# A change to a kernel

A Trainium2 kernel in Tile. Each change is traced through the code before it is run; then its result is given, and at the end why.

## The inputs

From the reference program:

~~~python
D_MODEL = 1024
BATCH = 1
SEQ = 1024
DEPTH = 1
DEC_BATCH = 8
DEC_SEQ = 4
PAST_LEN = 2048
PAGE_SIZE = 128
DN_HEADS = 4
DN_DK = 128
DN_DV = 128
CONV_W = 4
DN_CHUNK = 64
DN_QK = DN_HEADS * DN_DK
DN_V = DN_HEADS * DN_DV
CONV_DIM = 2 * DN_QK + DN_V
SW_GROUPS = ((128, 1), (512, 4), (2048, 16))
SW_HEADS = 4
SW_DH = 64
SW_W = SW_HEADS * SW_DH
SW_BLOCK = 128
IN_SIZES = (DN_QK, DN_QK, DN_V, DN_HEADS, DN_HEADS, DN_V) + (SW_W,) * (3 * len(SW_GROUPS))
IN_DIM = sum(IN_SIZES)
MIX_OUT = DN_V + SW_W
MEM_LEN = 256
MEM_HEADS = 4
MEM_DH = D_MODEL // MEM_HEADS
PEER_HEADS = 8
PEER_NKEYS = 128
PEER_N = PEER_NKEYS * PEER_NKEYS
PEER_DQ = 256
PEER_DHALF = PEER_DQ // 2
PEER_TOPK = 16
PEER_BLOCK = 128
NORM_EPS = 1e-6
kernel_name = 'hymba_deltanet_dilated_peer_step'
F32 = jnp.float32
~~~

The reference program's inputs, by name, type and shape:

~~~text
x_prompt: float32 [1, 1024, 1024]
x_sample: float32 [8, 4, 1024]
state_delta: float32 [1, 8, 4, 128, 128]
state_conv: float32 [1, 8, 3, 1536]
cache_win1: float32 [1, 8, 128, 2, 4, 64]
cache_win2: float32 [1, 8, 512, 2, 4, 64]
cache_win3: float32 [1, 8, 2048, 2, 4, 64]
cache_mem_kv: float32 [1, 8, 256, 2, 4, 256]
mem_prompt: float32 [1, 256, 1024]
g_mix: float32 [1, 1024]
w_in: float32 [1, 1024, 4360]
conv_w: float32 [1, 4, 1536]
a_log: float32 [1, 4]
dt_bias: float32 [1, 4]
g_onorm: float32 [1, 128]
w_out: float32 [1, 768, 1024]
g_memq: float32 [1, 1024]
g_memkv: float32 [1, 1024]
w_mq: float32 [1, 1024, 1024]
w_mkv: float32 [1, 1024, 2048]
w_mo: float32 [1, 1024, 1024]
g_ffn: float32 [1, 1024]
w_pq: float32 [1, 1024, 2048]
sub_keys: float32 [1, 8, 2, 128, 128]
expert_u: float32 [1, 16384, 1024]
expert_v: float32 [1, 16384, 1024]
g_final: float32 [1024]
~~~

## The kernel

This version passes the check below. Parts that the changes do not touch are left out, as marked.

~~~python
from contextlib import ExitStack
import numpy as np
import concourse.bacc as bacc
import concourse.bass as bass
import concourse.tile as tile
from concourse import bass_utils, mybir
from concourse._compat import with_exitstack
F32 = mybir.dt.float32
F32R = mybir.dt.float32r
BF16 = mybir.dt.bfloat16
I32 = mybir.dt.int32
U32 = mybir.dt.uint32
AF = mybir.ActivationFunctionType
ALU = mybir.AluOpType
AX = mybir.AxisListType
PSUM = bass.MemoryType.PSUM
DRAM = bass.MemoryType.DRAM
P = 128
D = 1024
KD = 8
NE = 16384
UT = 16
UG = 8
PACE = (5, 12)
NDT = 7
NTM = 5
SEQ = 1024
NS = 32
NB = 8
TD = 4
GROUPS = ((0, 256), (256, 384), (640, 384))
NMAX = 384 + NS
# ... lines 33 to 39 stand in the diff
DILS = (1, 4, 16)
WBS = (128, 512, 2048)
LEVELS = (1, 2, 4, 8, 16, 32, 64)
CF_PARTS = (("ident", 128), ("tri", 128), ("mean", 1), ("triS", 32),
            ("sameS", 32), ("sel4", 32), ("ones", 1),
            ("eps", 2), ("tok", 4), ("indb", 8), ("selh", 256))
CB_PARTS = (("bm", 256), ("iota16", 16), ("iota", 128), ("wm", 768), ("wmS", 480), ("lvl", 896), ("capT", 128), ("capN", 128), ("capTS", 32), ("capNS", 32), ("hh", 128))
def _offsets(parts):
    out, o = {}, 0
    for n, w in parts:
        out[n] = (o, w)
        o += w
    return out, o
CF_OFF, CF_N = _offsets(CF_PARTS)
CB_OFF, CB_N = _offsets(CB_PARTS)
def const_arrays():
# ... lines 56 to 64 left out
    cf("ident")[:] = np.eye(P)
# ... lines 66 to 70 left out
    same = (s[:, None] // TD) == (s[None, :] // TD)
# ... lines 72 to 75 left out
    cb("bm")[:] = ((s[None, :] // TD) == np.arange(NB)[:, None]).reshape(1, -1)
# ... lines 77 to 79 left out
    L = GROUPS[SG][1]
# ... lines 81 to 86 left out
    cf("indb")[:NS] = (s[:, None] // TD) == np.arange(NB)[None, :]
    cb("hh")[:] = ((i[:, None] // NS) % 2) == (i[None, :] // DH)
    for p in range(2):
        cf("selh")[:4, p * P:(p + 1) * P] = np.arange(4)[:, None] == (2 * p + i[None, :] // DH)
# ... lines 91 to 97 left out
    t = tok % TD
# ... lines 99 to 101 left out
    wmS[:, 0, P:] = np.where((ns // TD == tok // TD) & (ns <= tok), 0.0, NEG)
# ... lines 103 to 105 left out
    for n, w in enumerate(LEVELS):
        big = (q // (2 * w)) == (k // (2 * w))
        small = (q // w) == (k // w)
        lvl[:, n * P:(n + 1) * P] = big & ~small
    return f, b
class Kern:
    def __init__(self, ctx, tc, I, O):
        self.tc, self.nc, self.I, self.O = tc, tc.nc, I, O
        self.const = ctx.enter_context(tc.tile_pool(name="const", bufs=1))
        self.sb = ctx.enter_context(tc.tile_pool(name="sb", bufs=1))
        self.ps = ctx.enter_context(tc.tile_pool(name="ps", bufs=1, space=PSUM))
        self.dr = ctx.enter_context(tc.tile_pool(name="dr", bufs=1, space=DRAM))
        self.uid = 0
        self.turn = 0
    def t(self, shape, tag, bufs, dt=F32):
        self.uid += 1
        return self.sb.tile(list(shape), dt, tag=tag, name=f"{tag}_{self.uid}", bufs=bufs)
    def p(self, shape, tag="ps", dt=F32):
        self.uid += 1
        bufs = {"ps": 2, "tp": 2, "po": 1, "dl": 3}[tag]
        return self.ps.tile(list(shape), dt, tag=tag, name=f"{tag}_{self.uid}", bufs=bufs)
    def tmp(self, shape=(P, 4, P), dt=F32):
        if int(np.prod(shape[1:])) <= P:
            return self.t(shape, "tms", 5, dt)
        return self.t(shape, "tmp", NTM, dt)
    def dtmp(self, shape=(P, 4, P), dt=F32):
        return self.t(shape, "dtm", NDT, dt)
    def small(self, shape, dt=F32):
        return self.t(shape, "small", 6, dt)
# ... lines 135 to 141 left out
        nc, I = self.nc, self.I
# ... lines 143 to 146 left out
        self.C = {n: cf[:, o:o + w] for n, (o, w) in CF_OFF.items()}
        cb = self.const.tile([P, CB_N], BF16, name="cb")
        nc.gpsimd.dma_start(cb, I["cb"])
        self.CB = {n: cb[:, o:o + w] for n, (o, w) in CB_OFF.items()}
        identb = self.const.tile([P, P], BF16, name="identb")
        nc.vector.tensor_copy(identb, self.C["ident"])
# ... lines 153 to 197 left out
        nc.scalar.activation(r, q, AF.Sqrt, bias=self.C["eps"][:, :1])
# ... lines 199 to 207 left out
    def mem_kv(self):
        nc, I, O = self.nc, self.I, self.O
# ... lines 210 to 238 left out
        nc, I = self.nc, self.I
        t0, L = GROUPS[gi]
# ... lines 241 to 244 left out
        nc, I = self.nc, self.I
# ... lines 246 to 256 left out
            nc.tensor.transpose(q[:, b], ab[:, b * P:(b + 1) * P], self.C["ident"][:8, :8])
        nc.vector.tensor_copy(x[:, :nb], q[:, :nb])
        if gi == SG:
            nc.tensor.transpose(q[:NS, nb], ab[:, L:], self.C["ident"][:8, :8])
# ... lines 261 to 271 left out
        nc.scalar.activation(e, e, AF.Exp, scale=-1.0)
        nc.scalar.activation(e, e, AF.Ln, bias=1.0)
# ... lines 274 to 295 left out
    def delta_in(self, gi, L, n, h, a, stc, ncv, qk_all, vz_all, vzs, ssp):
        nc, C = self.nc, self.C
        nb = L // P
        smp = gi == SG
# ... lines 300 to 320 left out
            nc.tensor.transpose(vp[:m, b], vT[:, b * P:b * P + m], C["ident"])
# ... lines 322 to 331 left out
    def delta_l2(self, gi, L, n, qk, ssp):
        nc, C = self.nc, self.C
        nb = L // P
        smp = gi == SG
        ss = self.small((P, 2, 4, 4))
        for c, sc, bi in ((0, 128.0, 1), (1, 1.0, 0)):
# ... lines 338 to 347 left out
                    nc.tensor.matmul(rb[:, b * P:(b + 1) * P], ss[:, c, h, b:b + 1].to_broadcast([P, P]), C["ident"], start=True, stop=True)
                if smp:
                    nc.tensor.matmul(rb[:, L:], ss[:NS, c, h, nb:nb + 1].to_broadcast([NS, P]), C["ident"][:NS, :NS], start=True, stop=True)
                nc.vector.tensor_tensor(qk[:, c, h, :n], qk[:, c, h, :n], rb, op=ALU.mult)
    def delta_core(self, m, kT, qT, g, beta, tri, capT, capN, nlev):
        nc, C = self.nc, self.C
# ... lines 354 to 378 left out
        L = gN
# ... lines 380 to 390 left out
        ident = C["ident"][:m, :m]
# ... lines 392 to 398 left out
        for l in range(1, nlev):
            last = l == nlev - 1
# ... lines 401 to 427 left out
            nc.tensor.transpose(kp[:m, h, :], kT[:, h, :], self.C["ident"])
# ... lines 429 to 431 left out
    def out_norm(self, m, o, zg, dst):
        nc, C = self.nc, self.C
# ... lines 434 to 441 left out
        tp = self.p((P, 4, m), "dl")
        for h in range(4):
            nc.tensor.transpose(tp[:, h], on[:m, h], C["ident"][:m, :m])
        nc.scalar.activation(dst, tp, AF.Copy)
    def delta_block(self, b, qk, vz, gb, oT):
        nc, C, S = self.nc, self.C, self.S
# ... lines 448 to 451 left out
        dl = self.dsm((P, 4))
# ... lines 453 to 474 left out
        for h in range(4):
            nc.vector.scalar_tensor_tensor(S[:, h], S[:, h], dl[:, h:h + 1], q3[:, h], op0=ALU.mult, op1=ALU.add)
        os = self.dtmp()
        nc.scalar.activation(os, q2, AF.Copy)
        self.out_norm(P, os, vz[:, b, :, P:], oT[:, 0:4, bs])
    def delta_sample(self, L, qk, vzs, gb, oT):
        nc, C, I, O = self.nc, self.C, self.I, self.O
# ... lines 482 to 484 left out
        gc, eg, rl, qg, aT, Dt = self.delta_core(m, kT, qT, g, gb[:m, 3, 1], C["triS"][:m], self.CB["capTS"][:m], self.CB["capNS"][:m], 2)
        q1 = self.p((P, 4), "dl")
        nc.tensor.matmul(q1[:m], C["sameS"][:m], g, start=True, stop=True)
        ek = self.dsm((P, 4))
        nc.vector.tensor_tensor(ek[:m], q1[:m], gc[:m], op=ALU.subtract)
        nc.scalar.activation(ek[:m], ek[:m], AF.Exp)
        gi = self.dsm((P, 4, NB))
        nc.vector.tensor_tensor(gi[:m], g[:, :, None].to_broadcast([m, 4, NB]), C["indb"][:m, None, :].to_broadcast([m, 4, NB]), op=ALU.mult)
        q2 = self.p((P, 4, NB), "dl")
        nc.tensor.matmul(q2, C["ones"][:m].to_broadcast([m, P]), gi[:m], start=True, stop=True)
        dl = self.dsm((P, 4, NB))
        nc.scalar.activation(dl, q2, AF.Exp)
        kd = self.keys_decayed(m, kT, ek)
        bm = self.CB["bm"].rearrange("p (b t) -> p b t", b=NB)
        on = self.dtmp()
        for h in range(4):
            s = self.t((P, NB, P), "zz", 2)
            nc.sync.dma_start(s, I["state_delta"][h])
            kq = self.dtmp((P, 2, NB, NS))
            for i, src in enumerate((kT, qg)):
                nc.vector.tensor_tensor(kq[:, i], src[:, h, None, :].to_broadcast([P, NB, NS]), bm, op=ALU.mult)
            r = self.p((P, 3, P), "dl")
            for b in range(NB):
                nc.tensor.matmul(r[:m, 0], kq[:, 0, b], s[:, b], start=b == 0, stop=b == NB - 1)
            x = self.dtmp((P, 2, P))
            us = x[:, 1]
            nc.vector.scalar_tensor_tensor(x[:m, 0], r[:m, 0], eg[:m, h:h + 1], vzs[:m, 0, h], op0=ALU.mult, op1=ALU.subtract)
# ... lines 512 to 517 left out
            for b4 in range(2):
                bs = slice(4 * b4, 4 * b4 + 4)
                kb = self.dtmp()
                nc.vector.tensor_tensor(kb[:m], kd[:m, h:h + 1].to_broadcast([m, 4, P]), C["indb"][:m, bs, None].to_broadcast([m, 4, P]), op=ALU.mult)
                sp = self.p((P, 4, P), "dl")
                for b in range(4):
                    nc.tensor.matmul(sp[:, b], kb[:m, b], us[:m], start=True, stop=True)
                nc.vector.tensor_tensor(s[:, bs], s[:, bs], dl[:, h, bs, None].to_broadcast([P, 4, P]), op=ALU.mult)
                nc.vector.tensor_tensor(s[:, bs], s[:, bs], sp, op=ALU.add)
            nc.sync.dma_start(O["s_delta"][h], s)
        self.out_norm(m, on, vzs[:m, 1], oT[:, 0:4, L:L + NS])
    def win_proj(self, g, gi, L, n, a):
        nc = self.nc
        t0 = GROUPS[gi][0]
        smp = gi == SG
        w = self.wtile("w_in", 8 + 3 * g)
        wq = [self.t((P, n), "wq", 2) for _ in range(2)]
        for c in range(2):
            q = self.proj_T(w, c, a, n)
            if g == 2:
                nc.scalar.activation(wq[c][:, :L].rearrange("p (s i c) -> p i s c", s=4, c=4),
                                     q[:, :L].rearrange("p (i s c) -> p i s c", s=4, c=4), AF.Copy, scale=0.125)
                if smp:
                    nc.scalar.activation(wq[c][:, L:], q[:, L:], AF.Copy, scale=0.125)
            else:
                nc.scalar.activation(wq[c], q, AF.Copy, scale=0.125)
        w = self.wtile("w_in", 9 + 3 * g)
        kt = [self.t((P, SEQ), "wk", 2) for _ in range(2)]
        vt = [self.t((P, 12, P), "wv", 2) for _ in range(2)]
        k0, v0 = (P, 1) if g == 0 else (t0, 4 * gi)
        if gi > 0:
            for c in range(2):
                cs = slice(c * P, (c + 1) * P)
                if g == 0:
                    nc.sync.dma_start(kt[c][:, :P], self.hk[:, c])
                    nc.sync.dma_start(vt[c][:, 0], self.hv[:, cs])
                else:
                    nc.sync.dma_start(kt[c][:, :t0], self.kscr[g][:, c, :t0])
                    for j in range(gi):
# ... lines 557 to 562 stand in the diff
            if smp:
                nc.scalar.activation(ks[:, c, :], q[:, L:], AF.Copy)
        w = self.wtile("w_in", 10 + 3 * g)
        nb, lq = (L // P, P) if g == 0 else (4, L // 4)
        for b in range(nb):
            q = self.p((P, 256))
            if g == 2:
                ap = self.t((P, KD, lq), "zz", 2)
                nc.scalar.activation(ap.rearrange("p k (i c) -> p k i c", c=4),
                                     a[:, :, :L].rearrange("p k (i c) -> p k i c", c=16)[:, :, :, 4 * b:4 * b + 4], AF.Copy)
            for k in range(KD):
                lh = ap[:, k, :] if g == 2 else a[:, k, b * P:(b + 1) * P] if g == 0 else a[:, k, b:L:4]
                nc.tensor.matmul(q[:lq], lh, w[:, k, :], start=k == 0, stop=k == KD - 1)
            for c in range(2):
# ... lines 577 to 587 stand in the diff
            cs = slice(c * P, (c + 1) * P)
            if gi == 2:
                continue
            if g == 0:
                nc.sync.dma_start(self.hk[:, c], kt[c][:, k0 + L - P:k0 + L])
                nc.sync.dma_start(self.hv[:, cs], vt[c][:, v0 + nb - 1])
# ... lines 594 to 600 stand in the diff
        for c in range(2):
            cs = slice(c * P, (c + 1) * P)
            if g == 0:
                nc.sync.dma_start(O["p_wk0"][:, c], kt[c][:, L:L + P])
                nc.sync.dma_start(O["p_wv0"][:, cs], vt[c][:, L // P])
            elif g == 1:
                nc.sync.dma_start(O["p_wk1"][:, c], kt[c][:, 512:])
                ov = O["p_wv1"][:, cs].rearrange("(i r) c -> i r c", r=4)
                nc.sync.dma_start(ov[:32], vt[c][64:96, 4:8])
                nc.sync.dma_start(ov[32:], vt[c][:96, 8:12])
            else:
                nc.sync.dma_start(O["p_wk2"][:, c], kt[c])
                for j in range(3):
                    r = GROUPS[j][1] // 4
                    nc.sync.dma_start(O[f"p_wv2{j}"][:, :, cs], vt[c][:r, 4 * j:4 * j + 4])
    @staticmethod
# ... lines 617 to 636 left out
    def win_prompt(self, g, gi, L, wq, kt, vt, oT, run):
        nc, C = self.nc, self.C
        t0 = GROUPS[gi][0]
        wm = self.CB["wm"][:, g * 256:(g + 1) * 256]
# ... lines 641 to 643 left out
        for pr in range(2):
            po = self.p((P, nb, lq), "po")
            for hh in range(2):
                h = 2 * pr + hh
                hs = slice(hh * DH, (hh + 1) * DH)
                for bs in self.win_blocks(g, gi, nb):
# ... lines 650 to 657 left out
                    for j, b in enumerate(bs):
                        if g == 0:
                            q, k = wq[pr][hs, b * P:(b + 1) * P], kt[pr][hs, (b + 2) * P - nk:(b + 2) * P]
                        elif g == 1:
                            q, k = wq[pr][hs, b:L:4], kt[pr][hs, b:t0 + L:4]
                        else:
                            q = wq[pr][hs, b * lq:(b + 1) * lq]
                            k = kt[pr][hs, :t0 + L].rearrange("p (i c) -> p i c", c=16)[:, :, 4 * b:4 * b + 4]
                        nc.tensor.matmul(s[:lq, j, :], q, k, start=True, stop=False)
                        nc.tensor.matmul(s[:lq, j, :], self.identb[:, :lq], msk, start=False, stop=True)
                    nc.vector.tensor_reduce(ml[:lq, 0, bs[0]:bs[0] + m, h], s[:lq], axis=AX.X, op=ALU.max, negate=True)
                    e = self.tmp((P, m, nk))
                    for j, b in enumerate(bs):
                        nc.scalar.activation(e[:lq, j, :], s[:lq, j, :], AF.Exp, bias=ml[:lq, 0, b, h:h + 1],
                                             accum_out=ml[:lq, 1, b, h:h + 1])
                    for j, b in enumerate(bs):
# ... lines 674 to 678 left out
                        tp = self.p((P, nch, lq), "tp")
                        pt = self.tmp((P, nch, lq))
                        o = 0
                        for c, (vi, r) in enumerate(chunks):
                            nc.tensor.transpose(tp[:r, c, :], e[:lq, j, o:o + r], C["ident"][:lq, :lq])
                            o += r
                        r0 = chunks[0][1]
                        if nch > 1 and chunks[1][1] != r0:
                            nc.scalar.activation(pt[:r0, 0], tp[:r0, 0], AF.Copy)
                            nc.scalar.activation(pt[:chunks[1][1], 1:], tp[:chunks[1][1], 1:], AF.Copy)
                        else:
                            nc.scalar.activation(pt[:r0], tp[:r0], AF.Copy)
                        for c, (vi, r) in enumerate(chunks):
                            nc.tensor.matmul(po[hs, b, :], vt[pr][:r, vi, hs], pt[:r, c, :],
                                             start=c == 0, stop=c == nch - 1)
            ou = oT[:, 4 + pr, :L] if g == 0 else self.tmp((P, L))
            nc.scalar.activation(self.tokview(ou, g), self.blkview(po.rearrange("p b q -> p (b q)"), g), AF.Copy)
            ous.append(ou)
        self.win_merge(g, L, ml, ous, oT, run)
    def win_merge(self, g, L, ml, ous, oT, run):
        nc, C = self.nc, self.C
        nb, lq = (L // P, P) if g == 0 else (4, L // 4)
        new = []
        for i in range(2):
            dst = self.t((4, L), "mls", 4)
            q = self.p((4, nb, lq))
            for b in range(nb):
                nc.tensor.transpose(q[:, b, :], ml[:lq, i, b, :], C["ident"][:lq, :lq])
            nc.scalar.activation(self.tokview(dst, g), self.blkview(q.rearrange("p b q -> p (b q)"), g), AF.Copy)
            new.append(dst)
        if g == 0:
            run.extend(new)
            return
        M, l = run
        m1, l1 = new
        w = self.tmp((4, 2, L)) if L <= 256 else None
        ws = [w[:, 0], w[:, 1]] if w is not None else [self.tmp((4, L)) for _ in range(2)]
        nc.vector.tensor_tensor(ws[1], M, m1, op=ALU.min)
        nc.vector.tensor_tensor(ws[0], ws[1], M, op=ALU.subtract)
        if g == 1:
            nc.scalar.activation(M, ws[1], AF.Copy)
        nc.vector.tensor_tensor(ws[1], ws[1], m1, op=ALU.subtract)
        for x in ws:
            nc.scalar.activation(x, x, AF.Exp)
        nc.vector.tensor_tensor(l, l, ws[0], op=ALU.mult)
        nc.vector.tensor_tensor(l1, l1, ws[1], op=ALU.mult)
        nc.vector.tensor_tensor(l, l, l1, op=ALU.add)
        if g == 2:
            nc.vector.reciprocal(l, l)
            for x in ws:
                nc.vector.tensor_tensor(x, x, l, op=ALU.mult)
        for pr in range(2):
            o = oT[:, 4 + pr, :L]
            for x, d in zip(ws, (o, ous[pr])):
                q = self.p((P, L))
                nc.tensor.matmul(q, C["selh"][:4, pr * P:(pr + 1) * P], x, start=True, stop=True)
                nc.vector.tensor_tensor(d, d, q, op=ALU.mult)
            nc.vector.tensor_tensor(o, o, ous[pr], op=ALU.add)
    def diag(self, pr, t8, srcs):
        nc = self.nc
        z = self.tmp((P, 8, 64))
        nc.gpsimd.memset(z, 0.0)
        zf = z.rearrange("p t c -> p (t c)")
        for rows, hh, src in srcs:
            o = hh * NS + 8 * t8
            nc.vector.tensor_copy(zf[rows, o:o + 65 * 7 + 1:65], src[:, 8 * t8:8 * t8 + 8])
        return z
    def diag_b(self, srcs):
        nc = self.nc
        z = self.tmp((P, NB, 64))
        nc.gpsimd.memset(z, 0.0)
        for rows, hh, src in srcs:
# ... lines 751 to 759 stand in the diff
            q = wq[pr][:, L:]
            srcs = [(hsl[hh], hh, q[hsl[hh]]) for hh in range(2)]
            if g == 0:
                kk = self.t((P, NB, P), "zz", 2)
                nc.sync.dma_start(kk, I["ck0"][pr])
                z = self.diag_b(srcs)
                for b in range(NB):
                    nc.tensor.matmul(s[rows, :P], z[:, b], kk[:, b], start=b == 0, stop=False, skip_group_check=True)
            else:
                for t8 in range(4):
                    kk = self.t((P, 8, P), "zz", 2)
                    nc.sync.dma_start(kk, I[f"ck{g}"][pr, t8])
                    z = self.diag(pr, t8, srcs)
                    for t in range(8):
                        nc.tensor.matmul(s[rows, :P], z[:, t], kk[:, t], start=False, stop=False, skip_group_check=True)
            qd = self.tmp((P, 64))
            nc.gpsimd.memset(qd, 0.0)
            for hh in range(2):
                nc.vector.tensor_copy(qd[hsl[hh], hh * NS:(hh + 1) * NS], q[hsl[hh]])
# ... lines 779 to 834 stand in the diff
        for c in range(2):
            nc.tensor.transpose(tp[:NS, c, :], ks[:, c, :], C["ident"])
        nc.scalar.activation(kr[:NS], tp[:NS], AF.Copy)
        w = WBS[g]
# ... lines 839 to 845 stand in the diff
            step = 256
            for b in range(NB):
                for r in range(0, w - TD, step):
                    e = min(r + step, w - TD)
                    yield self.O[f"s_win{g}"][b, r:e], self.I[f"cache_win{g}"][b, r + TD:e + TD]
    def copy_after(self, ins, count=4):
        for _ in range(count):
            c = next(self.copies, None)
            if c is not None:
                with self.tc.issue_after(ins):
                    self.nc.sync.dma_start(*c)
    def add_proj(self, name, kn, src, n, h):
        nc = self.nc
        for i in range(4):
            w = self.t((P, KD, 256), "w", 2)
            nc.sync.dma_start(w[:, :kn], self.I[name][i])
            for c in range(2):
                d = h[:, 2 * i + c, :n]
                nc.vector.tensor_tensor(d, d, self.proj_T(w, c, src, n, kn), op=ALU.add)
    def mem_attn(self, gi, L, n, a, h):
        nc, C, I = self.nc, self.C, self.I
        nb = L // P
        mq = self.big((P, KD, NMAX))
        for i in range(4):
            w = self.wtile("w_mq", i)
            for c in range(2):
                nc.scalar.activation(mq[:, 2 * i + c, :n], self.proj_T(w, c, a, n), AF.Copy, scale=1.0 / 16.0)
        if gi == SG:
            self.mem_sample(L, mq)
        for hd in range(4):
            mk = self.tmp((P, 2, 256))
            nc.sync.dma_start(mk.rearrange("p a b -> p (a b)"), self.mscr[0, :, hd * 512:(hd + 1) * 512])
            mv = self.tmp((P, 2, 256))
            nc.sync.dma_start(mv.rearrange("p a b -> p (a b)"), self.mscr[1, :, hd * 512:(hd + 1) * 512])
            ptile = self.t((P, 2, 384), "zz", 2)
            for b0 in range(0, nb, 2):
                nn = min(2, nb - b0)
                s = self.p((P, nn, 256))
                for j in range(nn):
                    bs = slice((b0 + j) * P, (b0 + j + 1) * P)
                    for c in range(2):
                        nc.tensor.matmul(s[:, j], mq[:, 2 * hd + c, bs], mk[:, c, :], start=c == 0, stop=c == 1)
                e = self.tmp((P, nn, 2, P))
                self.softmax_rows(s, e.rearrange("p n a b -> p n (a b)"))
                tp = self.p((P, 2, nn, P), "tp")
                for j in range(nn):
                    for m in range(2):
                        nc.tensor.transpose(tp[:, m, j, :], e[:, j, m, :], C["ident"])
                nc.scalar.activation(ptile[:, :, b0 * P:(b0 + nn) * P], tp.rearrange("p m n q -> p m (n q)"), AF.Copy)
            for c in range(2):
                q = self.p((P, L), "dl")
                for m in range(2):
                    nc.tensor.matmul(q, mv[:, m, c * P:(c + 1) * P], ptile[:, m, :L], start=m == 0, stop=m == 1)
                nc.scalar.activation(mq[:, 2 * hd + c, :L], q, AF.Copy)
        self.add_proj("w_mo", KD, mq, n, h)
    def softmax_rows(self, s, e):
        nc = self.nc
        nn = s.shape[1]
        mx = self.small((P, nn))
        nc.vector.tensor_reduce(mx, s, axis=AX.X, op=ALU.max, negate=True)
        l = self.small((P, nn))
        for j in range(nn):
            nc.scalar.activation(e[:, j], s[:, j], AF.Exp, bias=mx[:, j:j + 1], accum_out=l[:, j:j + 1])
        nc.vector.reciprocal(l, l)
        for j in range(nn):
            nc.scalar.activation(e[:, j], e[:, j], AF.Copy, scale=l[:, j:j + 1])
    def mem_sample(self, L, mq):
        nc, C, I = self.nc, self.C, self.I
        bm = self.CB["bm"].rearrange("p (b t) -> p b t", b=NB)
        qz = []
        for hd in range(4):
            z = self.tmp((P, 2, NB, NS))
            for c in range(2):
                nc.vector.tensor_tensor(z[:, c], mq[:, 2 * hd + c, None, L:L + NS].to_broadcast([P, NB, NS]), bm, op=ALU.mult)
            qz.append(z)
        s = self.p((P, 256), "po")
        for b in range(NB):
            kk = self.t((P, KD, 256), "w", 2)
            nc.sync.dma_start(kk, I["cmk"][b])
            for hd in range(4):
                for c in range(2):
                    nc.tensor.matmul(s[hd * NS:(hd + 1) * NS], qz[hd][:, c, b], kk[:, 2 * hd + c, :],
                                     start=b == 0 and c == 0, stop=b == NB - 1 and c == 1, skip_group_check=True)
        e = self.tmp((P, 2, P))
        self.softmax_rows(s[:, None, :], e.rearrange("p a b -> p (a b)")[:, None, :])
        tp = self.p((P, 2, P))
        for m in range(2):
            nc.tensor.transpose(tp[:, m, :], e[:, m, :], C["ident"])
        pz = []
        for hd in range(4):
            z = self.tmp((P, 2, NB, NS))
            for m in range(2):
                nc.vector.tensor_tensor(z[:, m], tp[:, m, None, hd * NS:(hd + 1) * NS].to_broadcast([P, NB, NS]), bm, op=ALU.mult)
            pz.append(z)
        o = self.p((P, 256), "po")
        for b in range(NB):
            vv = self.t((P, 2, 4, 256), "w", 2)
            nc.sync.dma_start(vv, I["cmv"][b])
            for hd in range(4):
                for m in range(2):
                    nc.tensor.matmul(o[hd * NS:(hd + 1) * NS], pz[hd][:, m, b], vv[:, m, hd], start=b == 0 and m == 0,
                                     stop=b == NB - 1 and m == 1, skip_group_check=True)
        os = self.tmp((P, 2, P))
        nc.scalar.activation(os.rearrange("p a b -> p (a b)"), o, AF.Copy)
        tp2 = self.p((P, 2, P))
        for c in range(2):
            nc.tensor.transpose(tp2[:, c, :], os[:, c, :], C["ident"])
        for hd in range(4):
            nc.scalar.activation(mq[:, 2 * hd:2 * hd + 2, L:L + NS], tp2[:, :, hd * NS:(hd + 1) * NS], AF.Copy)
    def top16(self, m, src, vals, idx, w, width):
        nc = self.nc
        nc.vector.max(out=vals[:, 0:8], in_=src)
        nc.vector.max_index(idx[:, 0:8], vals[:, 0:8], src)
        nc.vector.match_replace(out=w, in_to_replace=vals[:, 0:8], in_values=src, imm_value=-3.0e38)
        nc.vector.max(out=vals[:, 8:16], in_=w)
        nc.vector.max_index(idx[:, 8:16], vals[:, 8:16], w)
    def peer_route(self, gi, L, n, f, hres):
        nc, C = self.nc, self.C
        nb = L // P
        blocks = [(P, b * P) for b in range(nb)] + ([(NS, L)] if gi == SG else [])
        nt = len(blocks)
        eid, gate = self.t((P, nt, P), "eid", 2, I32), self.t((P, nt, 8, 16), "gate", 2)
        for h in range(8):
            yield
            w = self.wtile("w_pq", h)
            sk = self.t((P, 2, P), "sk", 1)
            nc.sync.dma_start(sk, self.I["sub_keys"][:, 2 * h:2 * h + 2])
            sv = self.t((P, 4, 2, 16), "sv", 2)
            si = self.t((P, 4, 2, 16), "si", 2, mybir.dt.uint16)
            for c in range(2):
                qt = self.tmp((P, n))
                nc.scalar.activation(qt, self.proj_T(w, c, f, n), AF.Copy)
                s = self.p((P, 4, P))
                st = self.tmp((P, 4, P))
                for b, (m, c0) in enumerate(blocks):
# ... lines 981 to 984 left out
                for b, (m, c0) in enumerate(blocks):
                    wk = self.t((P, P), "tk", 3)
                    self.top16(m, st[:m, b, :], sv[:m, b, c], si[:m, b, c], wk[:m], P)
            if h == 0 and gi != SG:
                for b in range(nb):
                    self.rows(hres, b * P, P, self.hscr, GROUPS[gi][0] + b * P)
            hs = slice(16 * h, 16 * h + 16)
# ... lines 992 to 994 left out
        for b, (m, c0) in enumerate(blocks):
            self.softmax_gate(m, gate[:, b])
        self.picks[gi] = [(eid[:, b], gate[:, b].rearrange("p h k -> p (h k)")) for b in range(nt)]
    def select(self, m, sv, si, eid, cv):
        nc, C = self.nc, self.C
        nb = sv.shape[1]
        p = self.sel((P, 3, 16), U32)[:m, :nb]
        for b in range(nb):
            cand = self.t((P, 112), "tk", 3)
            for a0, na, w, o in ((0, 4, 16, 0), (4, 12, 4, 64)):
                nc.vector.tensor_tensor(cand[:m, o:o + na * w].rearrange("p (a b) -> p a b", a=na),
                                        sv[:, b, 0, a0:a0 + na, None].to_broadcast([m, na, w]),
                                        sv[:, b, 1, None, :w].to_broadcast([m, na, w]), op=ALU.add)
            wk = self.t((P, P), "tk", 3)
            self.top16(m, cand[:m], cv[:, b], p[:, b], wk[:m, :112], 112)
# ... lines 1010 to 1012 left out
        nc.vector.tensor_scalar(f, f, -16, 0, op0=ALU.add, op1=ALU.max)
        nc.vector.scalar_tensor_tensor(f, f, 12, p, op0=ALU.mult, op1=ALU.add)
# ... lines 1015 to 1022 left out
        nc.scalar.activation(ohv, abv[:, :, :, None].to_broadcast(sh), AF.Copy)
        nc.vector.tensor_tensor(ohv, ohv, self.CB["iota16"][:m, None, None, :].to_broadcast(sh), op=ALU.is_equal)
        nc.vector.tensor_tensor(ohv, ohv, sfv[:, :, None, :].to_broadcast(sh), op=ALU.mult)
        i12 = self.sel((P, 3, 2, 16))[:m, :nb]
        nc.vector.tensor_reduce(i12.rearrange("p n t k -> p (n t) k"), ohv, axis=AX.X, op=ALU.add)
        nc.vector.scalar_tensor_tensor(eid, i12[:, :, 0], 128.0, i12[:, :, 1], op0=ALU.mult, op1=ALU.add)
    def softmax_gate(self, m, cv):
        nc = self.nc
        mx = self.sel((P, 8))
        nc.vector.tensor_copy(mx[:m], cv[:m, :, 0])
        nc.vector.tensor_tensor(cv[:m], cv[:m], mx[:m, :, None].to_broadcast([m, 8, 16]), op=ALU.subtract)
        nc.scalar.activation(cv[:m], cv[:m], AF.Exp)
        sm = self.sel((P, 8))
        nc.vector.tensor_reduce(sm[:m], cv[:m], axis=AX.X, op=ALU.add)
        nc.vector.reciprocal(sm[:m], sm[:m])
        nc.vector.tensor_tensor(cv[:m], cv[:m], sm[:m, :, None].to_broadcast([m, 8, 16]), op=ALU.mult)
    def row(self):
        tag, bufs = self.ring[self.turn % len(self.ring)]
# ... lines 1041 to 1045 left out
    def experts(self, fr, eid, gate, acc, *extra):
        nc, I = self.nc, self.I
        hid = self.t((P, P), "hid", 1)
        for s in range(P):
            u = self.row()
            self.gather(I["expert_u"], eid[:, s:s + 1], u)
            nc.vector.tensor_tensor_reduce(out=u, in0=u, in1=fr, scale=1.0, scalar=0.0, op0=ALU.mult, op1=ALU.add,
                                           accum_out=hid[:, s:s + 1])
# ... lines 1054 to 1060 left out
        nc, I = self.nc, self.I
# ... lines 1062 to 1093 left out
    def hid_gather(self, eid, base):
# ... lines 1095 to 1102 left out
        def run():
# ... lines 1104 to 1107 left out
    def hid_select(self, eid, b):
        nc, C = self.nc, self.C
# ... lines 1110 to 1114 left out
        tp = self.p((P, P))
        nc.tensor.transpose(tp, i1f, C["ident"])
# ... lines 1117 to 1120 left out
        def run():
            for s in range(P // UT):
                H = self.t((P, P, UT), "w", 2)
                nc.sync.dma_start(H.rearrange("p g t -> p (g t)"), self.uscr[b * (P // UT) + s])
                for t4 in range(0, UT, 4):
# ... lines 1126 to 1135 left out
                    o1 = self.tmp((P, 4, P), BF16)
                    for j in range(4):
                        nc.vector.tensor_scalar(o1[:, j], self.CB["iota"], i1T[:, t0 + j:t0 + j + 1], None, op0=ALU.is_equal)
                    junk = self.tmp()
                    for j in range(4):
                        nc.vector.tensor_tensor_reduce(out=junk[:, j], in0=r[:, j], in1=o1[:, j], scale=1.0, scalar=0.0,
                                                       op0=ALU.mult, op1=ALU.add, accum_out=hT[:, t0 + j:t0 + j + 1])
                    yield
            tp = self.p((P, P))
            nc.tensor.transpose(tp, hT, C["ident"])
            nc.scalar.activation(hid, tp, AF.Copy)
        return hid, run()
    def scale_hidden(self, hid, gate):
        self.nc.scalar.activation(hid, hid, AF.Gelu_apprx_tanh)
        self.nc.vector.tensor_tensor(hid, hid, gate, op=ALU.mult)
    def experts_v(self, eid, c, acc, side=None, sel=iter(())):
        nc = self.nc
        for s in range(eid.shape[1]):
            v = self.row()
            d = self.gather(self.I["expert_v"], eid[:, s:s + 1], v)
            x = nc.vector.scalar_tensor_tensor(acc, v, c[:, s:s + 1], acc, op0=ALU.mult, op1=ALU.add)
# ... lines 1157 to 1162 left out
        for _ in sel:
            pass
    def peer_dense(self, gi, sel, hb, hs, e4, g4, side, hid):
        nc, C, O = self.nc, self.C, self.O
        t0, L = GROUPS[gi]
        nb = L // P
        for b in range(nb):
            nxt, run = self.hid_select(sel[b + 1][0], b + 1) if b < nb - 2 else (hb, iter(()))
# ... lines 1171 to 1174 left out
            self.experts_v(sel[b][0], hid, acc, side, run)
            self.finish(P, acc, O["y_p"][r0:r0 + P])
            if b == nb - 2:
                for _ in side:
# ... lines 1179 to 1185 left out
    def finish(self, m, acc, out):
        nc = self.nc
        gf = self.t((P, D), "gat", GAT)
        nc.gpsimd.dma_start(gf, self.I["g_final"].to_broadcast([P, D]))
        junk = self.t((P, D), "gat", GAT)
        ss = self.t((P, 1), "fs", 2)
        nc.scalar.activation(junk[:m], acc[:m], AF.Square, accum_out=ss[:m])
        nc.scalar.activation(ss[:m], ss[:m], AF.Sqrt, scale=1.0 / D, bias=self.C["eps"][:m, :1])
        nc.vector.reciprocal(ss[:m], ss[:m])
        nc.vector.scalar_tensor_tensor(acc[:m], acc[:m], ss[:m], gf[:m], op0=ALU.mult, op1=ALU.mult)
        nc.gpsimd.dma_start(out, acc[:m])
    def rows(self, src, c0, m, scr, r0):
        nc = self.nc
        for q4 in range(2):
            q = self.p((P, 4, P))
            for k in range(4):
                nc.tensor.transpose(q[:m, k, :], src[:, 4 * q4 + k, c0:c0 + m], self.C["ident"])
            st = self.tmp()
            nc.scalar.activation(st[:m], q[:m], AF.Copy)
            nc.sync.dma_start(scr[r0:r0 + m, q4 * 512:(q4 + 1) * 512], st[:m].rearrange("p a b -> p (a b)"))
    def base(self, gi):
        nc, I, O, C = self.nc, self.I, self.O, self.C
        smp = gi == SG
        t0, L = GROUPS[gi]
        nb = L // P
        n = L + (NS if smp else 0)
        a = self.x0
        if gi:
            a = self.t((P, KD, NMAX), "a", 2)
            self.load_x(gi, a)
# ... lines 1216 to 1225 stand in the diff
        qk = self.big((P, 2, 4, NMAX))
        vz = self.big((P, 3, 4, 256))
# ... lines 1228 to 1237 stand in the diff
            self.delta_in(gi, L, n, h, a, stc, ncv, qk, vz, vzs, ssp)
        self.delta_l2(gi, L, n, qk, ssp)
        next(mem, None)
        for i in range(3):
            if i < nb:
                self.delta_block(i, qk, vz, gb, oT)
            if i == 1 and smp:
                self.delta_sample(L, qk, vzs, gb, oT)
            windows(i)
            next(mem, None)
        if gi == 2:
            nc.sync.dma_start(O["p_convT"], self.hist)
# ... lines 1250 to 1256 stand in the diff
        a = self.t((P, KD, NMAX), "a", 2)
        self.norm_T(h, 1, n, a)
        self.mem_attn(gi, L, n, a, h)
        f = self.t((P, KD, NMAX), "a", 2)
        self.norm_T(h, 3, n, f)
        if gi != SG:
            for b in range(nb):
                self.rows(f, b * P, P, self.fscr, t0 + b * P)
        if smp:
            for b in range(nb):
                self.rows(h, b * P, P, self.hscr, t0 + b * P)
            self.rows_sample(L, n, h)
        return self.peer_route(gi, L, n, f, h), f
    def rows_sample(self, L, n, h):
        nc, C = self.nc, self.C
        for q4 in range(2):
            q = self.p((P, 4, P))
            st = self.tmp()
            nc.vector.memset(st, 0.0)
            for k in range(4):
                nc.tensor.transpose(q[:NS, k, :], h[:, 4 * q4 + k, L:n], C["ident"])
            nc.scalar.activation(st[:NS], q[:NS], AF.Copy)
            nc.sync.dma_start(self.sscr[1, :, q4 * 512:(q4 + 1) * 512], st.rearrange("p a b -> p (a b)"))
    def peer(self, gi, sel, side=None, run=iter(())):
        nc, O = self.nc, self.O
        t0, L = GROUPS[gi]
        nb = L // P
        for b in range(nb):
# ... lines 1285 to 1289 left out
            self.ring = RINGS[gi + (gi == 1 and b == nb - 1)]
            self.experts(fr, sel[b][0], sel[b][1], acc, *((side, run) if b == nb - 1 else ()))
            self.finish(P, acc, O["y_p"][r0:r0 + P])
# ... lines 1293 to 1300 left out
    def finish_sample(self, acc):
# ... lines 1302 to 1307 left out
        self.finish(NS, fin, self.O["y_s"])
    def run(self):
# ... lines 1310 to 1312 left out
        for gi in range(3):
# ... lines 1314 to 1316 left out
            for _ in route:
# ... lines 1318 to 1321 left out
        eid, _ = s2[2]
# ... lines 1323 to 1326 left out
        hid, run = self.hid_select(s2[0][0], 0)
        self.peer(1, s1, side, run)
# ... lines 1329 to 1376 left out
OUTS = {
# ... lines 1378 to 1394 left out
        wins.append(np.ascontiguousarray(np.stack([k, v], axis=1)[None, None]))
# ... lines 1396 to 1407 left out
def kernel(**inputs):
    arrays = host_inputs(inputs)
    nc = bacc.Bacc("TRN2", target_bir_lowering=False, num_devices=1)
    I = {n: nc.dram_tensor(n, a.shape, mybir.dt.from_np(a.dtype), kind="ExternalInput").ap() for n, a in arrays.items()}
    O = {n: nc.dram_tensor(n, s, F32, kind="ExternalOutput").ap() for n, s in OUTS.items()}
# ... lines 1413 to 1416 left out
~~~

## The check

Each version is built for the chip and then run in the instruction-level simulator with its race detector on. The run must end, and the outputs must be finite and agree with the reference within bounds. A version can fail by a data race, a semaphore race, a deadlock, NaN or inf, wrong values, a read of memory that it has not written, or a refusal by the build. The simulator fills memory that was never written with NaN and refuses most reads of bytes that still belong to an earlier tile. Tile gives a tile its slot at its first write; tiles of one tag take their slots in the order in which the code first writes them, while other ready work may be reordered; a deadlock over slots is found when the kernel is built.

## Change 1, to the kernel above

~~~diff
--- before.py
+++ after.py
@@ -33,7 +33,7 @@
 SG = 2
 GAT = 4
 ROW = ("gat", GAT)
-RINGS = ([ROW, ROW, ROW, ROW, ("vzs", 1), ("smp", 1)], [ROW], [ROW, ROW, ("wv", 2)])
+RINGS = ([ROW, ROW, ROW, ROW, ("vzs", 1)], [ROW], [ROW, ROW, ("wv", 2)])
 EPS = 1e-6
 DH = 64
 NEG = -1.0e30
@@ -557,6 +557,7 @@
                         r = GROUPS[j][1] // 4
                         nc.sync.dma_start(vt[c][:r, 4 * j:4 * j + 4], self.vscr[g][j, :r, :, cs])
         ks = self.t((P, 2, NS), "ks", 2) if smp else None
+        vs = None
         for c in range(2):
             q = self.proj_T(w, c, a, n)
             nc.scalar.activation(kt[c][:, k0:k0 + L], q[:, :L], AF.Copy)
@@ -577,11 +578,11 @@
                 nc.scalar.activation(vt[c][:lq, v0 + b, :], q[:lq, c * P:(c + 1) * P], AF.Copy)
         if smp:
             q = self.p((P, 256))
-            gs = slice(g * NS, (g + 1) * NS)
+            vs = self.t((P, 256), "vs", 2)
             for k in range(KD):
-                nc.tensor.matmul(q[gs], a[:, k, L:n], w[:, k, :], start=k == 0, stop=k == KD - 1)
-            nc.scalar.activation(self.vs[gs], q[gs], AF.Copy)
-            self.win_outputs_s(g, ks)
+                nc.tensor.matmul(q[:NS], a[:, k, L:n], w[:, k, :], start=k == 0, stop=k == KD - 1)
+            nc.scalar.activation(vs[:NS], q[:NS], AF.Copy)
+            self.win_outputs_s(g, ks, vs)
         if gi == 2:
             self.win_outputs_p(g, kt, vt)
         for c in range(2):
@@ -594,7 +595,7 @@
             else:
                 nc.sync.dma_start(self.kscr[g][:, c, t0:t0 + L], kt[c][:, t0:t0 + L])
                 nc.sync.dma_start(self.vscr[g][gi, :lq, :, cs], vt[c][:lq, v0:v0 + 4])
-        return wq, kt, vt, ks
+        return wq, kt, vt, ks, vs
     def win_outputs_p(self, g, kt, vt):
         nc, O = self.nc, self.O
         L = GROUPS[2][1]
@@ -751,9 +752,9 @@
             for b in range(NB):
                 nc.vector.tensor_copy(z[rows, b, hh * NS + b * TD:hh * NS + (b + 1) * TD], src[:, b * TD:(b + 1) * TD])
         return z
-    def s_scores(self, g, L, wq, ks, sc):
+    def s_scores(self, g, L, wq, ks):
         nc, I = self.nc, self.I
-        s = self.p((P, 160), "po")
+        s = self.p((P, 160), "tp")
         hsl = [slice(hh * DH, (hh + 1) * DH) for hh in range(2)]
         for pr in range(2):
             rows = slice(pr * DH, (pr + 1) * DH)
@@ -779,56 +780,62 @@
             nc.tensor.matmul(s[rows, P:], qd, ks[:, pr], start=False, stop=False, skip_group_check=True)
         nc.tensor.matmul(s[:, :P], self.identb, self.CB["wmS"][:, g * 160:g * 160 + P], start=False, stop=True, skip_group_check=True)
         nc.tensor.matmul(s[:, P:], self.identb, self.CB["wmS"][:, g * 160 + P:(g + 1) * 160], start=False, stop=True, skip_group_check=True)
-        nc.scalar.activation(sc[:, g * P:(g + 1) * P], s[:, :P], AF.Copy)
-        nc.scalar.activation(sc[:, 3 * P + g * NS:3 * P + (g + 1) * NS], s[:, P:], AF.Copy)
-    def win_sample(self, L, sc, oT):
-        nc, C, I, O = self.nc, self.C, self.I, self.O
-        mx = self.small((P, 1))
-        nc.vector.tensor_reduce(mx, sc, axis=AX.X, op=ALU.max, negate=True)
-        e = sc
-        l = self.small((P, 1))
-        nc.scalar.activation(e, sc, AF.Exp, bias=mx, accum_out=l)
-        nc.vector.reciprocal(l, l)
-        nc.scalar.activation(e, e, AF.Copy, scale=l)
-        op = self.p((P, P), "po")
+        return s
+    def win_sample(self, g, s, vs, run):
+        nc, C, I = self.nc, self.C, self.I
+        nm, l = self.small((P, 2)), self.small((P, 2))
+        nc.vector.tensor_reduce(nm[:, :1], s, axis=AX.X, op=ALU.max, negate=True)
+        e = self.tmp((P, 160))
+        nc.scalar.activation(e, s, AF.Exp, bias=nm[:, :1], accum_out=l[:, :1])
+        tp = self.p((P, 2, P))
+        pn = self.tmp((P, 2, P))
+        nc.tensor.transpose(tp[:, 0, :], e[:, :P], C["ident"])
+        nc.tensor.transpose(tp[:NS, 1, :], e[:, P:], C["ident"])
+        nc.scalar.activation(pn[:, 0], tp[:, 0], AF.Copy)
+        nc.scalar.activation(pn[:NS, 1], tp[:NS, 1], AF.Copy)
+        op = self.p((P, P), "tp")
         allp = slice(0, P)
-        tp = self.p((P, 4, P))
-        pn = self.tmp((P, 4, P))
-        for g in range(3):
-            nc.tensor.transpose(tp[:, g, :], e[:, g * P:(g + 1) * P], C["ident"])
-        nc.tensor.transpose(tp[:96, 3, :], e[:, 3 * P:], C["ident"])
-        nc.scalar.activation(pn[:, :3], tp[:, :3], AF.Copy)
-        nc.scalar.activation(pn[:96, 3], tp[:96, 3], AF.Copy)
         for pr in range(2):
             rows = slice(pr * DH, (pr + 1) * DH)
-            nc.tensor.matmul(op[rows], pn[:96, 3, rows], self.vs[:96, pr * P:(pr + 1) * P], start=True, stop=False, skip_group_check=True)
-        for g in range(3):
-            for pr in range(2):
-                rows = slice(pr * DH, (pr + 1) * DH)
-                srcs = [(allp, hh, pn[:, g, pr * DH + hh * NS:pr * DH + (hh + 1) * NS]) for hh in range(2)]
-                if g == 0:
-                    vv = self.t((P, NB, P), "zz", 2)
-                    nc.sync.dma_start(vv, I["cv0"][pr])
-                    z = self.diag_b(srcs)
-                    for b in range(NB):
-                        nc.tensor.matmul(op[rows], z[:, b], vv[:, b], start=False, stop=False, skip_group_check=True)
-                else:
-                    for t8 in range(4):
-                        vv = self.t((P, 8, P), "zz", 2)
-                        nc.sync.dma_start(vv, I[f"cv{g}"][pr, t8])
-                        z = self.diag(pr, t8, srcs)
-                        for t in range(8):
-                            nc.tensor.matmul(op[rows], z[:, t], vv[:, t], start=False, stop=g == 2 and t8 == 3 and t == 7,
-                                             skip_group_check=True)
+            nc.tensor.matmul(op[rows], pn[:NS, 1, rows], vs[:NS, pr * P:(pr + 1) * P], start=True, stop=False, skip_group_check=True)
+            srcs = [(allp, hh, pn[:, 0, pr * DH + hh * NS:pr * DH + (hh + 1) * NS]) for hh in range(2)]
+            for t8 in range(1 if g == 0 else 4):
+                vv = self.t((P, 8, P), "zz", 2)
+                nc.sync.dma_start(vv, I["cv0"][pr] if g == 0 else I[f"cv{g}"][pr, t8])
+                z = self.diag_b(srcs) if g == 0 else self.diag(pr, t8, srcs)
+                last = g == 0 or t8 == 3
+                for t in range(8):
+                    nc.tensor.matmul(op[rows], z[:, t], vv[:, t], start=False, stop=last and t == 7, skip_group_check=True)
+        O, M, d = run
+        if g == 0:
+            nc.scalar.activation(O, op, AF.Copy)
+            nc.scalar.activation(M[:, 0:1], nm[:, :1], AF.Copy)
+            nc.scalar.activation(d, l[:, :1], AF.Copy)
+            return
+        nc.scalar.activation(M[:, 1:2], nm[:, :1], AF.Copy)
+        w = self.small((P, 2))
+        nn = self.small((P, 1))
+        nc.vector.tensor_tensor(nn, M[:, 0:1], M[:, 1:2], op=ALU.min)
+        nc.vector.tensor_tensor(w, nn.to_broadcast([P, 2]), M, op=ALU.subtract)
+        nc.scalar.activation(w, w, AF.Exp)
+        nc.scalar.activation(M[:, 0:1], nn, AF.Copy)
+        nc.vector.tensor_tensor(l[:, :1], l[:, :1], w[:, 1:2], op=ALU.mult)
+        nc.vector.scalar_tensor_tensor(d, d, w[:, 0:1], l[:, :1], op0=ALU.mult, op1=ALU.add)
+        nc.scalar.activation(O, O, AF.Copy, scale=w[:, 0:1])
+        nc.vector.scalar_tensor_tensor(O, op, w[:, 1:2], O, op0=ALU.mult, op1=ALU.add)
+    def win_sample_out(self, L, run, oT):
+        nc, C = self.nc, self.C
+        O, _, d = run
+        nc.vector.reciprocal(d, d)
         om = self.tmp((P, P))
-        nc.vector.tensor_tensor(om, op, self.CB["hh"], op=ALU.mult)
+        nc.vector.scalar_tensor_tensor(om, O, d, self.CB["hh"], op0=ALU.mult, op1=ALU.mult)
         tp = self.p((P, P))
         nc.tensor.transpose(tp, om, C["ident"])
         o2 = self.tmp((P, P))
         nc.scalar.activation(o2, tp, AF.Copy)
         for pr in range(2):
             nc.vector.tensor_tensor(oT[:, 4 + pr, L:], o2[:, pr * DH:pr * DH + NS], o2[:, pr * DH + NS:(pr + 1) * DH], op=ALU.add)
-    def win_outputs_s(self, g, ks):
+    def win_outputs_s(self, g, ks, vs):
         nc, C, O = self.nc, self.C, self.O
         tp = self.p((P, 2, P))
         kr = self.tmp((P, 2, P))
@@ -839,7 +846,7 @@
         out = O[f"s_win{g}"]
         for b in range(NB):
             nc.sync.dma_start(out[b, w - TD:, 0, :], kr[b * TD:(b + 1) * TD].rearrange("p a b -> p (a b)"))
-            nc.sync.dma_start(out[b, w - TD:, 1, :], self.vs[g * NS + b * TD:g * NS + (b + 1) * TD])
+            nc.sync.dma_start(out[b, w - TD:, 1, :], vs[b * TD:(b + 1) * TD])
     def win_copies(self):
         for g in range(3):
             w = WBS[g]
@@ -1216,10 +1223,9 @@
         self.norm_T(a, 0, n, a)
         stc = ncv = None
         if smp:
-            smp_t = self.t((P, 1312), "smp", 1)
-            stc, ncv = (smp_t[:, o:o + 288].rearrange("p (c b j) -> p c b j", c=12, b=NB) for o in (736, 1024))
+            stc, ncv = (self.t((P, 12, NB, 3), x, 1) for x in ("stc", "ncv"))
+            srun = self.t((P, P), "so", 1), self.t((P, 2), "sm", 1), self.t((P, 1), "sd", 1)
             nc.sync.dma_start(stc, I["state_conv"])
-            sc, self.vs = smp_t[:, :480], smp_t[:, 480:736]
         gb = self.gates(gi, L, n, a)
         oT = self.t((P, 6, NMAX), "oT", 1)
         run = []
@@ -1228,10 +1234,10 @@
         vzs = self.t((P, 2, 4, P), "vzs", 1) if smp else None
         mem = self.mem_kv() if gi == 0 else iter(())
         def windows(i):
-            wq, kt, vt, ks = self.win_proj(i, gi, L, n, a)
+            wq, kt, vt, ks, vs = self.win_proj(i, gi, L, n, a)
             self.win_prompt(i, gi, L, wq, kt, vt, oT, run)
             if smp:
-                self.s_scores(i, L, wq, ks, sc)
+                self.win_sample(i, self.s_scores(i, L, wq, ks), vs, srun)
         next(mem, None)
         ssp = self.p((P, 2, 4, 4), "dl")
         for h in range(4):
@@ -1250,7 +1256,7 @@
             nc.sync.dma_start(O["p_delta"].rearrange("h k v -> k h v"), self.S)
         if smp:
             nc.sync.dma_start(O["s_convT"], ncv)
-            self.win_sample(L, sc, oT)
+            self.win_sample_out(L, srun, oT)
         h = self.big((P, KD, NMAX))
         self.load_x(gi, h)
         self.add_proj("w_out", 6, oT, n, h)
~~~

### Trace

1. The diff, in order.
- `RINGS`: entry `("smp", 1)` leaves ring 0.
- `win_proj`: a fresh `vs` tile (tag "vs", 2 slots, [128,256]) replaces rows `gs` of `self.vs`; `q[:NS]` replaces `q[gs]`; `vs` goes to `win_outputs_s` and into the return tuple.
- `s_scores`: `s` moves from PSUM tag "po" (1 bank) to "tp" (2 banks); the copies into `sc` go, and `s` is returned.
- `win_sample`: now per group, with running `O`, `M`, `d`; `op` on tag "tp", transposes on "ps".
- `win_sample_out`: final division, head mask `hh`, transpose, add into `oT`.
- `win_outputs_s`: reads `vs[b*TD:(b+1)*TD]`.
- `base`: tag "smp" becomes "stc", "ncv", "so", "sm", "sd"; call sites follow.

2. Space. The removed "smp" tile took 1312*4 = 5248 bytes per partition. The new tiles take 2*288*4 = 2304, 128*4 = 512, 8, 4 and 2*256*4 = 2048, about 4.9 KB even with small padding. Growth is not a concern. PSUM tags are unchanged at 2+2+1+3 = 8 banks.

3. Values path. `nc.tensor.matmul(q[:NS], a[:, k, L:n], w[:, k, :], start=k == 0 ...)` writes 32 rows and the copy fills `vs[:NS]`. Readers use rows 0..31 only: output DMAs rows 0..31, and `vs[:NS, pr*P:...]` as stationary or moving operand with `pn[:NS, 1, rows]`. Every byte read is written first, under the new name. Three groups over two slots reuse one slot only after the output DMAs and matmuls of the first group; Tile tracks those.

4. Merge arithmetic. For g=0, `O`, `M[:,0:1]`, `d` are written. For g=1, `M[:,1:2]` is written before `M` is read as two columns. `M` holds negated maxima, so the min is the negated new maximum and `nn - M` is old maximum minus new, at most 0. `d` becomes d*w0 + l*w1 and `O` becomes O*w0 + op*w1. `win_sample_out` divides by `d`. Question: does any vector instruction take two PSUM tensors? `scalar_tensor_tensor(O, op, w[:, 1:2], O, ...)` has only `op` in PSUM, which the Trainium skill's PSUM page allows. The algebra holds.

5. Slots. `s` takes one "tp" slot, `op` the other while `s` may already be free after the exponential; the transposes inside `win_sample` use the default "ps". `op` needs nothing that waits on a third "tp" tile. No cycle appears.

6. `op` accumulation. Its first matmul per `rows` has `start=True`: rows 0..63 clear quadrants 0 and 1, rows 64..127 clear 2 and 3, over the whole bank. All later ones add in columns 0..127. The `pr=1` start does not disturb quadrants 0 and 1. Sound.

7. `s` accumulation, g=0. `start=b == 0` clears each pair's two quadrants of the bank, then columns 0..127 accumulate; columns 128..159 meet clear bits and the `ks` matmul overwrites. The mask matmuls add. Sound on any bank.

8. `s` accumulation, g=1. The branch reads `nc.tensor.matmul(s[rows, :P], z[:, t], kk[:, t], start=False, stop=False, ...)`, and no matmul into `s` has `start=True`. The Trainium skill's PSUM page says a matmul without the first flag overwrites where the written bit is clear and adds where it is set, the bits belonging to a quadrant and column of the physical bank. So which tile last set bits in that bank?

9. On the old tag "po" the prior user was `win_prompt`'s `po`, [128, 4, 96] for g=1 (L=384, lq=96). `po[hs, b, :]` covers rows 0..63 and 64..127, so all four quadrants. With blocks taken in ascending order, the last start is b=3, columns 288..383, leaving 0..287 clear in every quadrant. Columns 0..159 of `s` then overwrite. That was the closing mechanism, and it came from tag "po".

10. On tag "tp" the prior users in group 1 are `tp = self.p((P, nch, lq), "tp")` with `nc.tensor.transpose(tp[:r, c, :], ...)`. Value rows per slot are `GROUPS[j][1] // 4`, i.e. 64, 96, 96, since `vt` is filled at `:lq` and `:r`. The chunk-building lines are left out, but no filled value slot exceeds 96 rows. So these transposes write at most partitions 0..95: quadrants 0 to 2. Does any of them touch partitions 96..127? None does.

11. Quadrant 3 of both "tp" banks therefore keeps older bits. The last two printed users before the g=1 loop were g=0's `s` (bits set on columns 0..159) and g=0's `op` (bits set on 0..127). Group 1 has 2*2*4 = 16 transposed tiles, an even number, so with rotating slots g=1's `s` lands where g=0's `s` was; the other slot would carry `op` instead. Either way columns 0..127 of quadrant 3 have set bits. Left-out delta lines might also use "tp", but the printed delta tiles use "dl".

12. Consequence: for pr=1, rows 96..127 (head 3), the first g=1 matmul adds to the old finite group-0 scores rather than overwriting them. Rows 0..95 depend on the transposes' clearing: the last of these writes columns 192..287, leaving 0..159 clear, so they are right. Group 2 has the same shape (lq=96), with quadrant 3 of the two banks holding group 1's `s` and `op`.

13. Could Tile's dependencies hide this? They order the accesses but clear no bits. Every operand is finite, so NaN is not expected. An accumulate onto an earlier tile's bytes could instead be refused as a stale read; the Trainium skill does not say how the simulator treats that.

14. Forecast: the build and the synchronisation look sound. Head 3's sample scores in groups 1 and 2 should contain stale sums, changing the softmax, `oT`, and then `y_s`. This is fixed by slot history rather than timing. Finite wrong values rank first, a refused stale read second.

Verdict before the run: it gives wrong values (chance of passing: 7 in 100).

### Result

The version read memory that it had not written, or went out of bounds.

~~~text
RuntimeError: Attempt to read data for psum tensor tp_2685_12346 (id: 734) accessed memory that's potentially conflicting with
  - tp_2463_11224 (line 126, id: 648)
~~~

## Trying a fix

Steps 8 to 12 found it: no matmul in the `else` branch of `s_scores` starts the bank. The refused access is tile `tp_2685`, likely the g=1 `s`, accumulating over bytes of the earlier `tp_2463`; line 126 is `self.ps.tile` in `p`.

~~~diff
--- before.py
+++ after.py
@@ -773,5 +773,5 @@
                     z = self.diag(pr, t8, srcs)
                     for t in range(8):
-                        nc.tensor.matmul(s[rows, :P], z[:, t], kk[:, t], start=False, stop=False, skip_group_check=True)
+                        nc.tensor.matmul(s[rows, :P], z[:, t], kk[:, t], start=t8 == 0 and t == 0, stop=False, skip_group_check=True)
             qd = self.tmp((P, 64))
             nc.gpsimd.memset(qd, 0.0)
~~~

For each `pr`, the first of the 32 matmuls now clears the bank on its own two quadrants. Later products add in columns 0 to 127, and the `ks` matmul overwrites columns 128 to 159, as in group 0. The pairs share no quadrant, so neither start harms the other. No tile or dependency is added. The remaining risk is a second fault in the merge or the left-out lines, hidden until now. Chance of passing: 90 in 100.

The patched version passed the check.

The pass confirms that a start per `rows` closes the refused read, and it shows no second fault in the merge; the patched version was not run on a chip. The patch cures the fault and gives up no part of the change. The patch changes only the first matmul per `rows` of the `else` branch, so the refused tile is an `s` of that branch. That it is the g=1 one and not the g=2 one is inferred, since the run names no instruction. `op` and the tiles in `mem_sample` already have their starts, so no other printed place needs mending.

## Why change 1 failed

By the Trainium skill's PSUM page, a matmul without the first flag adds where the written bit is set, and so reads the old bytes. Before the change, the preceding "po" tile likely left columns 0..159 clear in all four quadrants (the block order is in left-out lines), so `s` overwrote. By the same page a chip would add stale scores without an error (not run).

The trace in hindsight. The mechanism in steps 8 to 11, and in step 12 for rows 96..127, held; the outcome went wrong in steps 13 and 14. Step 13 left it open whether an accumulate onto an earlier tile's bytes "could instead be refused as a stale read", and step 14 ranked "Finite wrong values" first. The check printed with the kernel speaks for the refusal: the simulator "refuses most reads of bytes that still belong to an earlier tile". Here the accumulating matmul over set bits is such a read, and it comes before any output is compared, so the refused read had to rank first.

Step 12 also assumed, for rows 0..95 and without a quoted line, that an fp32 transpose clears the bank's bits as a start does; the PSUM page states this for transposes of 1- or 2-byte elements. The fault in rows 96..127 does not depend on it, and the patched version starts all four quadrants itself.

To carry over. When a PSUM accumulator without any `start=True` moves to another tag, or other tiles come to precede it in its bank, check which quadrants and columns the earlier tiles leave with written bits set. Where the bytes there still belong to an earlier tile, count an accumulate onto them as a read of that tile, which this simulator refuses before values are compared.
